# A change to a kernel

A Trainium2 kernel in Tile for eight cores. Each change is traced through the code before it is run; then its result is given, and at the end why.

## The inputs

From the reference program:

~~~python
D_MODEL = 2048
BATCH = 1
SEQ = 256
DEPTH = 2
N_MEM = 256
EPS = 1e-6
N_EVEN = (DEPTH + 1) // 2
N_ODD = DEPTH // 2
SB_HEADS = 4
SB_HEAD_DIM = 256
SB_WIDTH = SB_HEADS * SB_HEAD_DIM
SB_BLOCK = 128
SB_MASK_VALUE = -1e4
POOL_WINDOWS = (2, 4, 8, 16)
POOL_GROUPS = len(POOL_WINDOWS)
POOL_WIDTH = D_MODEL - SB_WIDTH
POOL_GROUP_DIM = POOL_WIDTH // POOL_GROUPS
EVEN_IN = 3 * SB_WIDTH + POOL_WIDTH
GLA_HEADS = 4
GLA_KEY_DIM = D_MODEL // 2
GLA_VAL_DIM = D_MODEL
GLA_HK = GLA_KEY_DIM // GLA_HEADS
GLA_HV = GLA_VAL_DIM // GLA_HEADS
GLA_GATE_RANK = 16
GLA_GATE_NORMALIZER = 16.0
GLA_CHUNK = 64
ODD_IN = 2 * GLA_KEY_DIM + 2 * GLA_VAL_DIM + GLA_GATE_RANK
X_HEADS = 4
X_HEAD_DIM = D_MODEL // X_HEADS
D_FF = -(-8 * D_MODEL // (3 * 256)) * 256
kernel_name = "stickbreak_pool_gla_hybrid_trunk"
F32 = jnp.float32
_drawn_inputs = setup_float32
def setup_float32(seed: int = 0) -> dict:
    key = jax.random.key(0)
    ks = jax.random.split(key, 20)
    def nrm(k, shape, fan_in):
        return jax.random.normal(k, shape, F32) * (fan_in ** -0.5)
    D = D_MODEL
    return {
        "x": jax.random.normal(ks[0], (BATCH, SEQ, D), F32),
        "mem": jax.random.normal(ks[1], (BATCH, N_MEM, D), F32),
        "norms": 1.0 + 0.1 * jax.random.normal(ks[2], (DEPTH, 6, D), F32),
        "mem_norm": 1.0 + 0.1 * jax.random.normal(ks[3], (D,), F32),
        "even_w_in": nrm(ks[4], (N_EVEN, D, EVEN_IN), D),
        "pool_w": nrm(ks[5], (N_EVEN, POOL_GROUPS, POOL_GROUP_DIM, POOL_GROUP_DIM), POOL_GROUP_DIM),
        "pool_scale": 1.0 + 0.1 * jax.random.normal(ks[6], (N_EVEN, POOL_WIDTH), F32),
        "even_w_out": nrm(ks[7], (N_EVEN, D, D), D),
        "odd_w_in": nrm(ks[8], (N_ODD, D, ODD_IN), D),
        "gla_gate_w": nrm(ks[9], (N_ODD, GLA_GATE_RANK, GLA_KEY_DIM), GLA_GATE_RANK),
        "gla_gate_b": 0.1 * jax.random.normal(ks[10], (N_ODD, GLA_KEY_DIM), F32),
        "gla_gnorm": 1.0 + 0.1 * jax.random.normal(ks[11], (N_ODD, GLA_HV), F32),
        "odd_w_out": nrm(ks[12], (N_ODD, GLA_VAL_DIM, D), GLA_VAL_DIM),
        "xattn_wq": nrm(ks[13], (DEPTH, D, D), D),
        "xattn_wk": nrm(ks[14], (DEPTH, D, D), D),
        "xattn_wv": nrm(ks[15], (DEPTH, D, D), D),
        "xattn_wo": nrm(ks[16], (DEPTH, D, D), D),
        "ffn_w_gate": nrm(ks[17], (DEPTH, D, D_FF), D),
        "ffn_w_up": nrm(ks[18], (DEPTH, D, D_FF), D),
        "ffn_w_down": nrm(ks[19], (DEPTH, D_FF, D), D_FF),
    }
def setup_float32(seed=0):
    import zlib
    import numpy as np
    out = dict(_drawn_inputs(seed))
    spreads = {}
    factors = {}
    for name, (base, spread) in spreads.items():
        noise = np.random.default_rng([zlib.crc32(name.encode()), seed]).standard_normal(out[name].shape)
        drawn = base * np.exp(spread * noise) if base else spread * noise
        out[name] = __import__('jax').numpy.asarray(drawn.astype(out[name].dtype))
    for name, factor in factors.items():
        out[name] = (out[name] * factor).astype(out[name].dtype)
    return out
def setup_inputs():
    return {k: jnp.asarray(v).astype(jnp.bfloat16) for k, v in setup_float32(0).items()}
~~~

## The kernel

This version passes the check below. Parts that the changes do not touch are left out, as marked.

~~~python
import numpy as np
import concourse.bass as bass
from concourse import mybir
from concourse.replica_groups import get_cc_xor_peer_info
ALL = ("core_a", "core_b", "hbm")
BF = mybir.dt.bfloat16
F32 = mybir.dt.float32
ACTF = mybir.ActivationFunctionType
OP = mybir.AluOpType
ET = mybir.EngineType
D = 2048
EPS = 1e-6
GROUPS = [list(range(8))]
NEG = -1e4
NSLOT = 14
AHEAD = 1.2
SET = "natural_log_exp_and_others"
BIG = 3e38
def input_shard_spec():
    col = (None, None, ALL)
    return {
        "x": col,
        "mem": col,
        "norms": col,
        "mem_norm": (ALL,),
        "even_w_out": col,
        "odd_w_out": col,
        "gla_gate_w": col,
        "gla_gate_b": (None, ALL),
        "gla_gnorm": (None, "hbm"),
        "xattn_wq": col,
        "xattn_wk": col,
        "xattn_wv": col,
        "xattn_wo": col,
        "ffn_w_gate": col,
        "ffn_w_up": col,
        "ffn_w_down": (None, ALL, None),
    }
def _core_table():
# ... lines 40 to 42 left out
    for c in range(8):
# ... lines 44 to 50 left out
        t[c, :, 258:386] = s * band[128:, 128:]
    return t
def Y(lat=0.0, *need, bulk=False):
    return lat, need, bulk
def kernel(tc, ins, outs):
    Kernel(tc, ins, outs).run()
class Kernel:
    def __init__(self, tc, ins, outs):
        self.tc, self.nc, self.ins, self.out = tc, tc.nc, ins, outs[0]
    def bc(self, dst, src, pattern, kind="repeat"):
        sem = self.sems.pop(0)
        inc = self.cc.remote_dma_broadcast_einops(dst, src, remote_sem=sem, **{kind: pattern})
        self.cc.wait_inc(sem, inc, acquire=[dst])
    def p2p(self, dst_of, src, acquire, own=False):
        sem = self.sems.pop(0)
        for arm in self.tc.SwitchCoreId([ET.Pool], n=128):
            par = arm.logical & 1
            p = get_cc_xor_peer_info(arm.logical, 1)
            self.cc.remote_dma(dst_of(par), src, remote_sem=sem, pid=p.peer_pid, routing_id=p.peer_routing_id, dma_engine_mask=p.peer_dma_mask)
            if own:
                self.cc.remote_dma(dst_of(par), src, remote_sem=sem, pid=arm.pa.pnc, routing_id=arm.pa.rid, dma_engine_mask=0xFFFF)
        self.cc.wait_inc(sem, 32 if own else 16, acquire=acquire)
    def bank(self):
        return self.pacc.tile([128, 512], F32, name="acc", tag="acc")
    def small(self, shape, dt=F32):
        return self.psm.tile(shape, dt, name="psm", tag="psm")
    SHARED = {(256, F32): ("f1", 8), (256, BF): ("b1", 6), (128, F32): ("fh", 6)}
    OWN = {"gr", "hsrc0", "hsrc1", "ssrc0", "ssrc1", "gss0", "gss1", "kt", "vt"}
    def wt(self, shape, name, dt=BF, bufs=2):
        n = int(np.prod(shape[1:]))
        own = name in self.OWN or (n, dt) not in self.SHARED or shape[0] != 128
        if own:
            return self.wk.tile(shape, dt, name=name, tag=name, bufs=bufs)
        tag, nb = self.SHARED[(n, dt)]
        return self.wk.tile(shape, dt, name=name, tag=tag, bufs=nb)
    def rep_b(self, ap, n):
        return ap.unsqueeze(1).to_broadcast([128, n, ap.shape[-1]])
    def mm(self, out, lhsT, rhs, start, stop):
        n = int(np.prod(rhs.shape[1:]))
        self.clock += n * (0.00208 if rhs.dtype == F32 else 0.00052)
        return self.nc.tensor.matmul(out, lhsT, rhs, start=start, stop=stop, skip_group_check=True)
    def run(self):
        tc, nc = self.tc, self.nc
        with (
            tc.sbuf_pool(name="const", bufs=1) as self.cp,
            tc.sbuf_pool(name="wts", bufs=1) as self.wp,
            tc.sbuf_pool(name="work", bufs=2) as self.wk,
            tc.tile_pool(name="pacc", bufs=4, space=bass.MemoryType.PSUM) as self.pacc,
            tc.tile_pool(name="psm", bufs=4, space=bass.MemoryType.PSUM) as self.psm,
# ... lines 100 to 105 left out
    def buffers(self):
        cp = self.cp
        self.shared = []
        def sh(shape, name, dt=BF):
            t = cp.tile(shape, dt, name=name)
            self.shared.append(t)
            return t
        self.hG = [sh([128, 8, 2, 128], f"hG{t}") for t in range(2)]
        self.oG = [sh([128, 8, 2, 128], f"oG{t}") for t in range(2)]
        flat = [o[:].rearrange("p r j f -> p (r j f)") for o in self.oG]
        self.rG = [[f[:, 1024 * j:1024 * j + 1024].rearrange("p (r f) -> p r f", r=8) for j in range(2)] for f in flat]
        self.mG = sh([128, 8, 2, 256], "mG")
        self.stG = [[sh([8, 128], f"stG{t}{g}", F32) for g in range(2)] for t in range(2)]
        self.stM = sh([8, 256], "stM", F32)
# ... lines 120 to 125 left out
    def consts(self):
        nc, cp, ins = self.nc, self.cp, self.ins
        g = nc.gpsimd
        self.ident = cp.tile([128, 128], BF, name="ident")
        g.memset(self.ident[:], 1.0)
        g.affine_select(out=self.ident[:], in_=self.ident[:], pattern=[[-1, 128]], compare_op=OP.is_equal, fill=0.0, base=0, channel_multiplier=1)
        self.ones_c = cp.tile([128, 1], BF, name="ones_c")
        g.memset(self.ones_c[:], 1.0)
        self.ones8 = cp.tile([8, 128], F32, name="ones8")
        g.memset(self.ones8[:], 1.0 / D)
        self.ones1 = cp.tile([1, 128], F32, name="ones1")
        g.memset(self.ones1[:], 1.0 / 512)
        self.eps = cp.tile([128, 1], F32, name="eps")
        g.memset(self.eps[:], EPS)
        self.onesf = cp.tile([128, 128], F32, name="onesf")
        g.memset(self.onesf[:], 1.0)
        self.tri = cp.tile([128, 128], F32, name="tri")
        g.affine_select(out=self.tri[:], in_=self.onesf[:], pattern=[[-1, 128]], compare_op=OP.is_ge, fill=0.0, base=0, channel_multiplier=1)
        self.cap = cp.tile([128, 256], F32, name="cap")
        g.memset(self.cap[:], BIG)
        g.affine_select(out=self.cap[:, 128:256], in_=self.cap[:, 128:256], pattern=[[1, 128]], compare_op=OP.is_gt, fill=NEG, base=0, channel_multiplier=-1)
        self.caus = cp.tile([128, 256], F32, name="caus")
        g.memset(self.caus[:], 1.0)
        g.affine_select(out=self.caus[:, 128:256], in_=self.caus[:, 128:256], pattern=[[1, 128]], compare_op=OP.is_ge, fill=0.0, base=0, channel_multiplier=-1)
        self.rst = cp.tile([128, 128], F32, name="rst")
        g.memset(self.rst[:], 1.0)
        g.memset(self.rst[:, 0:1], 0.0)
        g.memset(self.rst[:, 64:65], 0.0)
    def load_small(self):
        nc, cp, ins = self.nc, self.cp, self.ins
        pid = nc.sync.partition_id()
        self.pid = pid
        self.dmas = []
        self.arrive = {}
        self.loaded = 0.0
        self.xin = cp.tile([128, 2, 256], BF, name="xin")
        nc.sync.dma_start(out=self.xin[:], in_=ins["x"][0].rearrange("(t p) c -> p t c", p=128))
        rows = cp.tile([38, 128], BF, name="rows")
        nc.sync.dma_start(out=rows[0:24, :], in_=ins["norms"].rearrange("l i (j p) -> (l i j) p", p=128))
        nc.sync.dma_start(out=rows[24:26, :], in_=ins["mem_norm"].rearrange("(j p) -> j p", p=128))
        nc.sync.dma_start(out=rows[26:28, :], in_=ins["gla_gnorm"].rearrange("o (j p) -> (o j) p", p=128))
        nc.sync.dma_start(out=rows[28:29, :], in_=ins["gla_gate_b"][:, :])
        nc.sync.dma_start(out=rows[29:37, :], in_=ins["pool_scale"].rearrange("o (j p) -> (o j) p", p=128))
        self.rows = rows
        self.memin = cp.tile([128, 2, 256], BF, name="memin")
        nc.sync.dma_start(out=self.memin[:], in_=ins["mem"][0].rearrange("(t p) c -> p t c", p=128))
        table = nc.inline_tensor(_core_table())
        self.ctab = cp.tile([128, 386], F32, name="ctab")
        nc.sync.dma_start(out=self.ctab[:], in_=table[bass.ds(pid, 1), :, :].rearrange("o p f -> (o p) f"))
    def slot(self, name):
        return self.wp.tile([128, 2048], BF, name=name, tag="w", bufs=NSLOT)
    def wdma(self, out, in_):
        d = self.nc.sync.dma_start(out=out, in_=in_)
        mb = int(np.prod(out.shape)) * 2 / 2**20
        left = AHEAD
        for prev, pmb in reversed(self.dmas):
            left -= pmb
            if left < 0:
                info = mybir.DependencyInfo(mybir.DependencyClass.Sync, mybir.DependencyReason.DATA)
                self.tc.add_manual_dep(d.ins, prev.ins.name, info, reason="few loads in flight")
                break
        self.dmas.append((d, mb))
        self.loaded += mb
    def eta(self):
        return 4.0 + 3.9 * self.loaded
    def load_w(self, name, src, n=256):
        per = 2048 // n
        res = []
        v = src.rearrange("(j p) c -> p j c", p=128)
        for i in range(16 // per):
            t = self.slot(f"{name}_{i}")[:].rearrange("p (j c) -> p j c", c=n)
            self.wdma(t, v[:, i * per:(i + 1) * per, :])
            res.append(t)
        self.arrive[name] = self.eta()
        return lambda k: res[k // per][:, k % per, :]
    def load_in0(self):
        off = (self.pid % 2) * 1024 + (self.pid // 2) * 256
        src = self.ins["even_w_in"][0]
        wa, self.win0v = [self.load_w(f"win0{i}", src[:, bass.ds(off + 2048 * i, 256)]) for i in range(2)]
        self.win0 = lambda k, c: wa(k)[:, 128 * c:128 * c + 128]
    def load_in1(self):
        nc, pid = self.nc, self.pid
        src = self.ins["odd_w_in"][0]
        self.w1a = self.cp.tile([128, 16, 16], BF, name="w1a")
        self.wdma(self.w1a[:], src[:, 6144:6160].rearrange("(j p) c -> p j c", p=128))
        self.gw = self.cp.tile([16, 128], BF, name="gw")
        nc.sync.dma_start(out=self.gw[:], in_=self.ins["gla_gate_w"][0])
        self.w1k = self.load_w("w1k", src[:, bass.ds(pid * 128 + 1024, 128)], 128)
        self.w1q = self.load_w("w1q", src[:, bass.ds(pid * 128, 128)], 128)
        self.w1v = self.load_w("w1v", src[:, bass.ds(pid * 256 + 2048, 256)])
        self.w1r = self.load_w("w1r", src[:, bass.ds(pid * 256 + 4096, 256)])
    def xw(self, which, l):
        return self.load_w(f"w{which}{l}", self.ins["xattn_w" + which][l])
    def load_ffn(self, l):
        nc, ins = self.nc, self.ins
        gs = []
        for i in range(8):
            t = self.wp.tile([128, 2, 1408], BF, name=f"wgu{i}", tag="gu", bufs=8)
            rs = slice(256 * i, 256 * i + 256)
            self.wdma(t[:, :, 0:704], ins["ffn_w_gate"][l, rs, :].rearrange("(j p) c -> p j c", p=128))
            self.wdma(t[:, :, 704:1408], ins["ffn_w_up"][l, rs, :].rearrange("(j p) c -> p j c", p=128))
            gs.append(t)
            self.arrive[f"gu{l}{i}"] = self.eta()
        wd = []
        for i in range(6):
            t = self.slot(f"wd{i}")
            if i == 0:
                self.wdma(t[64:128, :], ins["ffn_w_down"][l, 0:64, :])
                self.wdma(t[0:64, :], ins["ffn_w_down"][l, 0:64, :])
            else:
                self.wdma(t[:], ins["ffn_w_down"][l, 128 * i - 64:128 * i + 64, :])
            wd.append(t)
        self.arrive[f"wd{l}"] = self.eta()
        return gs, wd
    def prologue(self):
        nc, cp = self.nc, self.cp
        nc.scalar.preload_act_table_set(SET)
        pc = self.small([128, 38], BF)
        nc.tensor.transpose(pc[:, 0:37], self.rows[0:37, :], self.ident[0:37, 0:37])
        self.cols = cp.tile([128, 38], F32, name="cols")
        nc.vector.tensor_copy(out=self.cols[:, 0:37], in_=pc[:, 0:37])
    def gcol(self, l, i, j):
        k = (l * 6 + i) * 2 + j
        return self.cols[:, k:k + 1]
    def stat_send(self, src_sq, dst, n=128, J=2):
        nc = self.nc
        row = self.small([1, n])
        for j in range(J):
            self.mm(row[:], self.ones_c[:], src_sq[:, j, :], j == 0, j == J - 1)
        rs = self.wt([1, n], f"srow{n}", F32)
        nc.vector.tensor_copy(out=rs[:], in_=row[:])
        self.bc(dst, rs[:], "R p f -> S (R p) f")
    def rstd(self, psum, n, name, bufs=2):
        nc = self.nc
        r = self.wt([128, n], name, F32, bufs)
        nc.scalar.activation(out=r[:], in_=psum, func=ACTF.Ln, bias=self.eps[:])
        nc.scalar.activation(out=r[:], in_=r[:], func=ACTF.Exp, scale=-0.5)
        return r
    def rep_stat(self, st, n, name, bufs=2):
        ps = self.small([128, n])
        self.mm(ps[:], self.ones8[:], st, True, True)
        return self.rstd(ps[:], n, name, bufs=bufs)
    def col_stat(self, st, name):
        ps = self.small([128, 1])
        self.mm(ps[:], st, self.ones8[:, 0:1], True, True)
        return self.rstd(ps[:], 1, name)
    def next_st(self, t):
        g = self.stgen[t] % 2
        self.stgen[t] += 1
        return self.stG[t][g]
    def send_h(self, t, h):
        self.bc(self.hG[t][:], h, "R p j f -> S p R j f")
    def start_x(self, t):
        nc = self.nc
        ps = self.small([128, 2, 128], BF)
        for j in range(2):
            nc.tensor.transpose(ps[:, j, :], self.xin[:, t, 128 * j:128 * j + 128], self.ident[:])
        xs = self.cp.tile([128, 2, 128], F32, name=f"xs{t}")
        h = self.wt([128, 2, 128], f"hsrc{t}")
        for j in range(2):
            nc.vector.tensor_scalar(out=h[:, j, :], in0=ps[:, j, :], scalar1=self.gcol(0, 0, j), scalar2=None, op0=OP.mult)
        self.send_h(t, h[:])
        sq = self.wt([128, 2, 128], "sq")
        nc.scalar.activation(out=sq[:], in_=ps[:], func=ACTF.Square)
        nc.vector.tensor_copy(out=xs[:], in_=ps[:])
        self.xs[t] = xs
        st = self.next_st(t)
        self.cur_st[t] = st
        return lambda: self.stat_send(sq, st[:])
    def hk(self, t, k):
        return self.hG[t][:, k // 2, k % 2, :]
    def start_mem(self):
        nc = self.nc
        mt = self.wt([128, 2, 256], "mt", bufs=1)
        sq = self.wt([128, 2, 256], "msq", bufs=1)
        for t in range(2):
            ps = self.small([128, 2, 128], BF)
            for j in range(2):
                nc.tensor.transpose(ps[:, j, :], self.memin[:, t, 128 * j:128 * j + 128], self.ident[:])
            nc.scalar.activation(out=sq[:, :, 128 * t:128 * t + 128], in_=ps[:], func=ACTF.Square)
            for j in range(2):
                nc.vector.tensor_scalar(out=mt[:, j, 128 * t:128 * t + 128], in0=ps[:, j, :], scalar1=self.cols[:, 24 + j:25 + j], scalar2=None, op0=OP.mult)
        self.bc(self.mG[:], mt[:], "R p j f -> S p R j f")
        self.stat_send(sq, self.stM[:], n=256)
    def mem_stat(self):
        nc = self.nc
        ps = self.small([128, 256])
        self.mm(ps[:], self.ones8[:], self.stM[:], True, True)
        self.rsm = self.cp.tile([128, 256], F32, name="rsm")
        nc.scalar.activation(out=self.rsm[:], in_=ps[:], func=ACTF.Ln, bias=self.eps[:])
        nc.scalar.activation(out=self.rsm[:], in_=self.rsm[:], func=ACTF.Exp, scale=-0.5)
        pc = self.small([128, 2])
        for i in range(2):
            self.mm(pc[:, i:i + 1], self.stM[:, 128 * i:128 * i + 128], self.ones8[:, 0:1], True, True)
        self.rsmc = self.cp.tile([128, 2], F32, name="rsmc")
        nc.scalar.activation(out=self.rsmc[:], in_=pc[:], func=ACTF.Ln, bias=self.eps[:])
        nc.scalar.activation(out=self.rsmc[:], in_=self.rsmc[:], func=ACTF.Exp, scale=-0.5)
    def filler(self):
        nc = self.nc
        yield Y(3.5)
        self.mem_stat()
        for l in range(2):
            w = self.W[f"wk{l}"]
            ps = self.bank()
            for c in range(2):
                for q in range(2):
                    yield Y(0, f"wk{l}", bulk=True)
                    for k in range(8 * q, 8 * q + 8):
                        self.mm(ps[:, 256 * c:256 * c + 256], w(k)[:, 128 * c:128 * c + 128], self.mG[:, k // 2, k % 2, :], k == 0, k == 15)
            kt = self.wt([128, 2, 256], "kt", bufs=2)
            nc.vector.tensor_tensor(out=kt[:], in0=ps[:].rearrange("p (c m) -> p c m", c=2), in1=self.rep_b(self.rsm[:], 2), op=OP.mult)
            self.kT[l] = kt
            self.event(f"kT{l}", 0.8)
            w = self.W[f"wv{l}"]
            ps = self.bank()
            for c in range(2):
                for q in range(2):
                    yield Y(0, f"wv{l}", bulk=True)
                    for k in range(8 * q, 8 * q + 8):
                        self.mm(ps[:, 256 * c:256 * c + 256], self.mG[:, k // 2, k % 2, 128 * c:128 * c + 128], w(k), k == 0, k == 15)
            v = self.wt([128, 2, 256], "vt", bufs=2)
            for c in range(2):
                nc.vector.tensor_scalar(out=v[:, c, :], in0=ps[:, 256 * c:256 * c + 256], scalar1=self.rsmc[:, c:c + 1], scalar2=None, op0=OP.mult)
            self.vm[l] = v
            self.event(f"vm{l}", 0.8)
            if l == 0:
                yield Y(0, "wout0", bulk=True)
                yield from self.fold_pool()
    def fold_pool(self):
        nc = self.nc
        pwT = self.wp.tile([128, 2048], BF, name="pwT")[:].rearrange("p (g a d) -> p g a d", g=4, a=2)
        for g in range(4):
            ps = self.small([128, 2, 256], BF)
            for a in range(2):
                for b in range(2):
                    nc.tensor.transpose(ps[:, b, 128 * a:128 * a + 128], self.pw[:, g, a, 128 * b:128 * b + 128], self.ident[:])
            for b in range(2):
                k = 29 + 2 * g + b
                nc.scalar.activation(out=pwT[:, g, b, :], in_=ps[:, b, :], func=ACTF.Copy, scale=self.cols[:, k:k + 1])
            if g % 2:
                yield Y(0.3, bulk=True)
        self.wpl = self.wp.tile([128, 2048], BF, name="wpl")[:].rearrange("p (g a d) -> p g a d", g=4, a=2)
        for g in range(4):
            ps = self.bank()
            for a in range(2):
                for b in range(2):
                    self.mm(ps[:, 256 * a:256 * a + 256], pwT[:, g, b, 128 * a:128 * a + 128], self.W["wout0"](8 + 2 * g + b), b == 0, b == 1)
            nc.vector.tensor_copy(out=self.wpl[:, g, :, :], in_=ps[:].rearrange("p (a n) -> p a n", a=2))
            if g % 2:
                if g == 3:
                    self.event("wpl", 0.8)
                yield Y(0, bulk=True)
    def finish(self, t, y, l, i, nxt):
        nc = self.nc
        xs = self.xs[t]
        sq = self.wt([128, 2, 128], "sq")
        nc.scalar.activation(out=sq[:], in_=y, func=ACTF.Square)
        yield Y(0.6)
        st = self.next_st(t)
        self.stat_send(sq, st[:])
        yg = self.wt([128, 2, 128], "yg", F32)
        for j in range(2):
            nc.scalar.activation(out=yg[:, j, :], in_=y[:, j, :], func=ACTF.Copy, scale=self.gcol(l, i, j))
        if nxt is not None:
            ygg = self.wt([128, 2, 128], "ygg", F32)
# ... lines 391 to 395 left out
        yield Y(1.7)
        rs = self.rep_stat(st[:], 128, "rsf")
        if nxt is not None:
            nc.vector.tensor_tensor(out=ygg[:], in0=ygg[:], in1=self.rep_b(rs[:], 2), op=OP.mult)
            h = self.wt([128, 2, 128], f"hsrc{t}")
            nc.vector.tensor_tensor(out=h[:], in0=ygg[:], in1=xg[:], op=OP.add)
            self.send_h(t, h[:])
        nc.vector.tensor_tensor(out=yg[:], in0=yg[:], in1=self.rep_b(rs[:], 2), op=OP.mult)
        if nxt is not None:
            nc.vector.tensor_tensor(out=xs[:], in0=xs[:], in1=yg[:], op=OP.add)
            sq2 = self.wt([128, 2, 128], "sq")
            nc.scalar.activation(out=sq2[:], in_=xs[:], func=ACTF.Square)
            yield Y(2.4)
# ... lines 409 to 411 left out
            yield Y(1.6)
        else:
            o = self.wt([128, 2, 128], "obf")
            nc.vector.tensor_tensor(out=o[:], in0=xs[:], in1=yg[:], op=OP.add)
            yield Y(1.6)
            ps = self.small([128, 256], BF)
            for j in range(2):
                nc.tensor.transpose(ps[:, 128 * j:128 * j + 128], o[:, j, :], self.ident[:])
            ob = self.wt([128, 256], "ob")
            nc.vector.tensor_copy(out=ob[:], in_=ps[:])
            self.bc(self.oG[t][:], ob[:].rearrange("p (j f) -> p j f", j=2), "R p j f -> S p R j f")
            nc.sync.dma_start(out=self.out[0, 128 * t:128 * t + 128, :], in_=self.oG[t][:].rearrange("p r j f -> p (r j f)"))
    def send_o(self, t, o):
        self.bc(self.oG[t][:], o[:], "R p j f -> S p R j f")
    def out_proj(self, t, w):
        ps = self.small([128, 2, 128])
        for c in range(2):
            for k in range(16):
                self.mm(ps[:, c, :], w(k)[:, 128 * c:128 * c + 128], self.oG[t][:, k // 2, k % 2, :], k == 0, k == 15)
        return ps[:]
    def even(self, t):
        nc = self.nc
        yield Y(2.0, "win00", "win01")
        st = self.cur_st[t]
        ps = self.small([128, 2, 128])
        for c in range(2):
            for k in range(16):
                self.mm(ps[:, c, :], self.win0(k, c), self.hk(t, k), k == 0, k == 15)
        rs = self.rep_stat(st[:], 128, "rsp")
        rs1 = self.col_stat(st[:], "rs1")
        A = self.wt([128, 2, 128], "A")
        nc.vector.tensor_tensor(out=A[:], in0=ps[:], in1=self.rep_b(rs[:], 2), op=OP.mult)
        self.p2p(lambda par: self.qk[t][:, par, :, :], A[:], [self.qk[t][:]], own=True)
        pv = self.small([128, 256])
        for k in range(16):
            self.mm(pv[:], self.hk(t, k), self.win0v(k), k == 0, k == 15)
        V = self.cp.tile([128, 256], BF, name=f"V{t}")
# ... lines 449 to 453 left out
        W = 128 * nb
# ... lines 455 to 462 left out
        nc.scalar.activation(out=az[:, 0:W], in_=z[:, 0:W], func=ACTF.Abs)
        nc.scalar.activation(out=az[:, 0:W], in_=az[:, 0:W], func=ACTF.Exp, scale=-1.0)
        nc.scalar.activation(out=az[:, 0:W], in_=az[:, 0:W], func=ACTF.Ln, bias=1.0)
        sp = self.wt([128, 256], "sp", F32)
# ... lines 467 to 488 left out
        self.send_o(t, o)
        yield Y(2.4, "wout0", "wpl")
        def w0(k):
            r, j = k // 2, k % 2
            return self.W["wout0"](r + j) if r % 2 == 0 else self.wpl[:, r // 2, j, :]
        y = self.out_proj(t, w0)
        yield from self.finish(t, y, 0, 1, (0, 2))
    def xattn(self, t, l):
        nc = self.nc
        yield Y(0, f"wq{l}", f"kT{l}")
        wq = self.W[f"wq{l}"]
        ps = self.small([128, 2, 128])
        for c in range(2):
            for k in range(16):
                self.mm(ps[:, c, :], wq(k)[:, 128 * c:128 * c + 128], self.hk(t, k), k == 0, k == 15)
        rs = self.rep_stat(self.cur_st[t][:], 128, "rsp")
        q = self.wt([128, 2, 128], "q")
        nc.vector.scalar_tensor_tensor(out=q[:], in0=ps[:], scalar=512.0 ** -0.5, in1=self.rep_b(rs[:], 2), op0=OP.mult, op1=OP.mult)
        yield Y(1.2)
        s = self.small([128, 256])
        for c in range(2):
            self.mm(s[:], q[:, c, :], self.kT[l][:, c, :], c == 0, c == 1)
        ssrc = self.wt([128, 256], f"ssrc{t}", F32, 1)
        nc.vector.tensor_copy(out=ssrc[:], in_=s[:])
        self.p2p(lambda par: self.xS[t][:], ssrc[:], [self.xS[t][:]])
        nc.vector.tensor_tensor(out=ssrc[:], in0=ssrc[:], in1=self.xS[t][:], op=OP.add)
        nm = self.wt([128, 1], "nm", F32)
        nc.vector.tensor_reduce(out=nm[:], in_=ssrc[:], axis=mybir.AxisListType.X, op=OP.max, negate=True)
        den = self.wt([128, 1], "den", F32)
        p = self.wt([128, 256], "p", F32)
        nc.scalar.activation(out=p[:], in_=ssrc[:], func=ACTF.Exp, bias=nm[:], accum_out=den[:])
        nc.vector.reciprocal(out=den[:], in_=den[:])
        pb = self.wt([128, 256], "pb")
        nc.vector.tensor_scalar(out=pb[:], in0=p[:], scalar1=den[:], scalar2=None, op0=OP.mult)
        yield Y(3.8, f"vm{l}")
        pt = self.small([128, 256], BF)
        for j in range(2):
            nc.tensor.transpose(pt[:, 128 * j:128 * j + 128], pb[:, 128 * j:128 * j + 128], self.ident[:])
        pT = self.wt([128, 2, 128], "pT")
        nc.vector.tensor_copy(out=pT[:], in_=pt[:].rearrange("p (j f) -> p j f", j=2))
        yield Y(0.5)
        po = self.small([128, 2, 128])
        for c in range(2):
            for b in range(2):
                self.mm(po[:, c, :], self.vm[l][:, b, 128 * c:128 * c + 128], pT[:, b, :], b == 0, b == 1)
        o = self.wt([128, 2, 128], "osrc")
        nc.vector.tensor_copy(out=o[:], in_=po[:])
        self.send_o(t, o)
        yield Y(2.4, f"wo{l}")
        y = self.out_proj(t, self.W[f"wo{l}"])
        yield from self.finish(t, y, l, 3, (l, 4))
    def ffn(self, t, l):
        nc = self.nc
        yield Y(0, f"gu{l}0", *([f"up{l}"] if t else []))
        wg, wd = self.W[f"gu{l}"], self.W[f"wd{l}"]
        rs = self.rep_stat(self.cur_st[t][:], 128, "rsff")
        banks = [self.bank() for _ in range(3)]
        for jg in range(8):
# ... lines 547 to 552 left out
        T = self.wt([128, 6, 128], "ffT", F32, 1)
        V = self.wt([128, 6, 128], "ffV", F32, 1)
        S = self.wt([128, 6, 128], "ffS", BF, 1)
# ... lines 556 to 558 left out
        nc.vector.memset(S[0:64, 0, :], 0.0)
        nc.vector.tensor_tensor(out=T[:, 0:4, :], in0=v[0], in1=self.rep_b(rs[:], 4), op=OP.mult)
        nc.vector.tensor_tensor(out=T[:, 4:6, :], in0=v[1][:, 0:2, :], in1=self.rep_b(rs[:], 2), op=OP.mult)
        nc.scalar.activation(out=S[64:128, 0:4, :], in_=T[0:64, 0:4, :], func=ACTF.Silu)
        nc.scalar.activation(out=S[0:64, 1:5, :], in_=T[64:128, 0:4, :], func=ACTF.Silu)
        nc.scalar.activation(out=S[64:128, 4:6, :], in_=T[0:64, 4:6, :], func=ACTF.Silu)
        nc.scalar.activation(out=S[0:64, 5, :], in_=T[64:128, 4, :], func=ACTF.Silu)
        nc.scalar.preload_act_table_set(SET)
        nc.vector.tensor_tensor(out=V[:, 0:3, :], in0=v[1][:, 1:4, :], in1=self.rep_b(rs[:], 3), op=OP.mult)
        nc.vector.tensor_tensor(out=V[:, 3:6, :], in0=v[2][:, 0:3, :], in1=self.rep_b(rs[:], 3), op=OP.mult)
        nc.vector.tensor_tensor(out=act[:, 0:4, :], in0=V[:, 0:4, :], in1=S[:, 0:4, :], op=OP.mult)
        nc.vector.tensor_tensor(out=act[:, 4:6, :], in0=V[:, 4:6, :], in1=S[:, 4:6, :], op=OP.mult)
        yield Y(4.5, f"wd{l}")
        for j in range(2):
            src = self.wt([128, 8, 128], f"a2a{j}", bufs=1)
            for half in range(2):
                ps = self.bank()
                for s in range(4):
                    ct = 2 * (4 * half + s) + j
                    for k in range(6):
                        self.mm(ps[:, 128 * s:128 * s + 128], wd[k][:, 128 * ct:128 * ct + 128], act[:, k, :], k == 0, k == 5)
                dst = src[:, 4 * half:4 * half + 4, :]
                pv = ps[:].rearrange("p (s q) -> p s q", s=4)
                if half == 0:
                    nc.scalar.activation(out=dst, in_=pv, func=ACTF.Copy)
                    yield Y(0, bulk=True)
                else:
                    nc.vector.tensor_copy(out=dst, in_=pv)
            self.bc(self.rG[t][j], src[:], "R p S f -> S p R f", kind="rearrange")
            if j == 0:
                yield Y(0, bulk=True)
        yield Y(2.6)
        ps = self.small([128, 2, 128])
        for j in range(2):
            for r in range(8):
                self.mm(ps[:, j, :], self.ident[:], self.rG[t][j][:, r, :], r == 0, r == 7)
        yield from self.finish(t, ps[:], l, 5, (1, 0) if l == 0 else None)
    def odd(self, t):
        nc = self.nc
# ... lines 598 to 600 left out
        for k in range(16):
            self.mm(pa[:], self.w1a[:, k, :], self.hk(t, k), k == 0, k == 15)
        rs = self.rep_stat(st[:], 128, "rsp")
        rs1 = self.col_stat(st[:], "rs1")
        a = self.wt([16, 128], "ga")
        nc.vector.tensor_tensor(out=a[:], in0=pa[:], in1=rs[0:16, :], op=OP.mult)
        pqk = self.small([128, 2, 128])
        for i, w in enumerate((self.w1k, self.w1q)):
# ... lines 609 to 612 left out
        u = self.wt([128, 128], "gu", F32)
        nc.vector.tensor_scalar(out=u[:], in0=pg[:], scalar1=self.cols[:, 28:29], scalar2=-1.0, op0=OP.add, op1=OP.mult)
        e = self.wt([128, 128], "ge", F32)
        nc.scalar.activation(out=e[:], in_=u[:], func=ACTF.Abs)
        nc.scalar.activation(out=e[:], in_=e[:], func=ACTF.Exp, scale=-1.0)
        nc.scalar.activation(out=e[:], in_=e[:], func=ACTF.Ln, bias=1.0)
        qk = self.wt([128, 2, 128], "gqk", F32)
        nc.vector.tensor_tensor(out=qk[:], in0=pqk[:], in1=self.rep_b(rs[:], 2), op=OP.mult)
        kk, qq = qk[:, 0, :], qk[:, 1, :]
        nc.vector.scalar_tensor_tensor(out=u[:], in0=u[:], scalar=0.0, in1=e[:], op0=OP.max, op1=OP.add)
# ... lines 623 to 627 left out
        E = self.wt([128, 4, 128], "gE", F32, 1)
        G = {}
        for nm, src, i in (("qi", qq, 0), ("ki", kk, 1), ("ks", kk, 3), ("qx", qq, 2)):
            for n in range(2):
# ... lines 632 to 634 left out
                elif i == 1:
                    nc.scalar.activation(out=E[:, 1, ns], in_=b[:, ns], func=ACTF.Exp, scale=-1.0, bias=b[:, 64 * n + 32:64 * n + 33])
                elif i == 3:
                    nc.scalar.activation(out=E[:, 3, ns], in_=b[:, ns], func=ACTF.Exp, scale=-1.0, bias=b[:, 64 * n + 63:64 * n + 64])
            if i == 2:
                nc.scalar.activation(out=E[:, 2, :], in_=b[:], func=ACTF.Exp)
            o = self.wt([128, 128], "g" + nm + str(t), bufs=1)
            if nm[0] == "q":
                nc.vector.scalar_tensor_tensor(out=o[:], in0=src, scalar=1.0 / 16, in1=E[:, i, :], op0=OP.mult, op1=OP.mult)
            else:
                nc.vector.tensor_tensor(out=o[:], in0=src, in1=E[:, i, :], op=OP.mult)
            G[nm] = o
# ... lines 647 to 650 left out
        if t == 1:
            P = self.gla[0]
            kc = self.wt([128, 128], "gkc", bufs=1)
            nc.vector.tensor_scalar(out=kc[:, 0:64], in0=P["ks"][:, 0:64], scalar1=P["dec"][:, 1:2], scalar2=None, op0=OP.mult)
            nc.vector.tensor_copy(out=kc[:, 64:128], in_=P["ks"][:, 64:128])
            qc = self.wt([128, 128], "gqc", bufs=1)
            nc.vector.tensor_copy(out=qc[:, 0:64], in_=G["qx"][:, 0:64])
            nc.vector.tensor_scalar(out=qc[:, 64:128], in0=G["qx"][:, 64:128], scalar1=dec[:, 0:1], scalar2=None, op0=OP.mult)
# ... lines 659 to 663 left out
        V = self.cp.tile([128, 256], BF, name=f"gv{t}")
# ... lines 665 to 672 left out
        ps = self.small([128, 256])
# ... lines 674 to 678 left out
            self.mm(ps[:, 0:128], kc[:], qc[:], True, True)
        ss = self.wt([128, 256], f"gss{t}", F32, 1)
        nc.gpsimd.memset(ss[64:128, o0:o0 + 64], 0.0)
        if t == 1:
            nc.vector.tensor_copy(out=ss[:, 0:128], in_=ps[:, 0:128])
        nc.vector.tensor_copy(out=ss[0:64, o0:o0 + 128], in_=ps[0:64, o0:o0 + 128])
        nc.vector.tensor_copy(out=ss[64:128, o0 + 64:o0 + 128], in_=ps[64:128, o0 + 64:o0 + 128])
        W = 128 * (t + 1)
        self.p2p(lambda par: self.gS[t][:], ss[:, 0:W], [self.gS[t][:]])
        r = self.wt([128, 2, 128], "gr", F32)
        nc.vector.tensor_tensor(out=r[:], in0=pr[:], in1=self.rep_b(rs[:], 2), op=OP.mult)
        sg = self.wt([128, 2, 128], "gsg", F32)
        nc.scalar.activation(out=sg[:], in_=r[:], func=ACTF.Exp, scale=-1.0)
        nc.vector.tensor_scalar(out=sg[:], in0=sg[:], scalar1=1.0, scalar2=None, op0=OP.add)
        nc.vector.reciprocal(out=sg[:], in_=sg[:])
        for c in range(2):
            nc.vector.scalar_tensor_tensor(out=r[:, c, :], in0=r[:, c, :], scalar=self.cols[:, 26 + c:27 + c], in1=sg[:, c, :], op0=OP.mult, op1=OP.mult)
        sm = self.wt([128, 256], "gsm", F32)
        nc.vector.tensor_tensor(out=sm[:, 0:W], in0=ss[:, 0:W], in1=self.gS[t][:], op=OP.add)
        sb = self.wt([128, 256], "gsb")
        nc.vector.tensor_tensor(out=sb[:, 0:W], in0=sm[:, 0:W], in1=self.caus[:, 256 - W:256], op=OP.mult)
        yield Y(3.6)
        po = self.small([128, 2, 128])
        for c in range(2):
            for i in range(t + 1):
                self.mm(po[:, c, :], self.gla[i]["v"][:, 128 * c:128 * c + 128], sb[:, 128 * i:128 * i + 128], i == 0, i == t)
        sq = self.wt([128, 2, 128], "sq")
        nc.scalar.activation(out=sq[:], in_=po[:], func=ACTF.Square)
        og = self.wt([128, 2, 128], "og", F32)
        yield Y(0.6)
        row = self.small([1, 128])
        for j in range(2):
            self.mm(row[:], self.ones_c[:], sq[:, j, :], j == 0, j == 1)
        rw = self.wt([1, 128], f"orow{t}", F32, 1)
        nc.vector.tensor_copy(out=rw[:], in_=row[:])
        self.p2p(lambda par: self.oS[t][:], rw[:], [self.oS[t][:]])
        nc.vector.tensor_tensor(out=og[:], in0=po[:], in1=r[:], op=OP.mult)
        yield Y(1.6)
        rep = self.small([128, 128])
# ... lines 718 to 726 left out
    def half(self, t):
        for l in range(2):
            yield from (self.even(t), self.odd(t))[l]
            yield from self.xattn(t, l)
            yield from self.ffn(t, l)
    def event(self, name, lat):
        self.arrive[name] = self.clock + lat
# ... lines 734 to 751 left out
            try:
                lat, s[2], s[3] = next(s[0])
                s[1] = self.clock + lat
            except StopIteration:
                live.remove(s)
    def body(self):
        self.xs, self.cur_st, self.gla, self.kT, self.vm, self.Vt, self.W = {}, {}, {}, {}, {}, {}, {}
        self.clock = 5.0
        self.load_small()
        self.consts()
        W = self.W
        self.load_in0()
        W["wk0"], W["wv0"] = self.xw("k", 0), self.xw("v", 0)
        self.pw = self.slot("pw")[:].rearrange("p (g a d) -> p g a d", g=4, a=2)
        self.wdma(self.pw, self.ins["pool_w"][0].rearrange("g (a p) d -> p g a d", p=128))
        W["wout0"] = self.load_w("wout0", self.ins["even_w_out"][0])
        W["wq0"], W["wo0"] = self.xw("q", 0), self.xw("o", 0)
        W["gu0"], W["wd0"] = self.load_ffn(0)
        self.load_in1()
        W["wk1"], W["wv1"] = self.xw("k", 1), self.xw("v", 1)
        W["wout1"] = self.load_w("wout1", self.ins["odd_w_out"][0])
        W["wq1"], W["wo1"] = self.xw("q", 1), self.xw("o", 1)
        W["gu1"], W["wd1"] = self.load_ffn(1)
        self.prologue()
        a = self.start_x(0)
        a()
        b = self.start_x(1)
        b()
        self.start_mem()
        self.drive([self.half(0), self.half(1), self.filler()])
~~~

## The check

Each version is built for the chip and then run in the instruction-level simulator with its race detector on. The run must end, and the outputs must be finite and agree with the reference within bounds. A version can fail by a data race, a semaphore race, a deadlock, NaN or inf, wrong values, a read of memory that it has not written, or a refusal by the build. The simulator fills memory that was never written with NaN and refuses most reads of bytes that still belong to an earlier tile. Tile gives a tile its slot at its first write; tiles of one tag take their slots in the order in which the code first writes them, while other ready work may be reordered; a deadlock over slots is found when the kernel is built.

## Change 1, to the kernel above

~~~diff
--- before.py
+++ after.py
@@ -12,7 +12,7 @@
 EPS = 1e-6
 GROUPS = [list(range(8))]
 NEG = -1e4
-NSLOT = 14
+NSLOT = 40
 AHEAD = 1.2
 SET = "natural_log_exp_and_others"
 BIG = 3e38
~~~

### Trace

1. The diff has one hunk: `NSLOT = 14` becomes `NSLOT = 40`. The constant is read in one printed place, `slot`: `return self.wp.tile([128, 2048], BF, name=name, tag="w", bufs=NSLOT)`. It touches the tag "w" of the SBUF pool "wts" only. No PSUM bank, semaphore, shape or index carries the constant.

2. Size of one slot. A tile `[128, 2048]` in BF holds 2048 × 2 = 4096 bytes per partition. The old tag took 14 × 4096 = 57344 bytes, or 56 KiB. The new tag takes 40 × 4096 = 163840 bytes, or 160 KiB. Growth is 104 KiB per partition, so a space sum is needed.

3. Would fewer than 40 slots ever be claimed? Count the tiles of tag "w" in `body` order.
   - `load_in0` makes two `load_w` calls with n=256, per = 8, so 2 tiles each: 4.
   - `wk0`, `wv0` bring the count to 8, `pw` to 9, `wout0` to 11, `wq0` and `wo0` to 15.
   - `load_ffn(0)` takes 6 for `wd`: 21.
   - `load_in1`: `w1k` and `w1q` use n=128, per = 16, 1 tile each; `w1v` and `w1r` 2 each: 27.
   - `wk1`, `wv1`: 31; `wout1`: 33; `wq1`, `wo1`: 37; `wd1`: 43.

   With 43 tiles for 40 slots, every slot has a tile, so no reading of the pool trims the 160 KiB.

4. The rest of the pool "wts". `load_ffn` has `t = self.wp.tile([128, 2, 1408], BF, name=f"wgu{i}", tag="gu", bufs=8)`: 2 × 1408 × 2 = 5632 bytes, times 8 = 45056. `pwT` and `wpl` are each `self.wp.tile([128, 2048], BF, ...)` under their own tags: 4096 each, 8192 together. Pool total: 163840 + 45056 + 8192 = 217088 bytes = 212 KiB.

5. What is the limit? The Trainium skill's SBUF page gives 224 KiB active per partition on trn2, with about 208 KiB usable after the 16 KiB descriptor scratch. That is about 212,800 bytes usable, and the pool "wts" alone is about 4,300 bytes above it. This margin is within 5 KiB, so the other pools have to be added.

6. Pool "const", bufs=1, printed tiles only.
   - `hG`: 2 × 8·2·128·2 = 2 × 4096 = 8192. `oG`: 8192. `mG`: 8·2·256·2 = 8192. Sum 24576.
   - `stG`: 4 × 512 = 2048; `stM`: 1024. A tile on 8 partitions still takes its bytes on all partitions. Sum 27648.
   - `cap` and `caus`: 1024 each; `tri`, `onesf`, `rst`: 512 each; `ctab`: 1544; `xin` and `memin`: 1024 each. Sum 27648 + 7176 = 34824.
   - `xs0`, `xs1`, `rsm`: 1024 each, sum 37896.

   217088 + 37896 = 254984 bytes, about 249 KiB. That is above even the full 229376 bytes of active SRAM, so the exact size of the scratch does not matter.

7. Pool "work" adds more. `SHARED` gives ("f1", 8) at 1024 bytes = 8192, ("b1", 6) at 512 = 3072, and ("fh", 6) at 512 = 3072. `ffT` and `ffV` are 6·128·4 = 3072 each, and `a2a0` and `a2a1` 2048 each. That is at least 24576 further bytes, for about 273 KiB. With NSLOT at 14 the same items come to 273 − 104 = 169 KiB, which is consistent with a version that fits.

8. Could pools overlap in time and share bytes? The printed `with` opens "const", "wts" and "work" together in `run`, and `body` uses all three through to the end. Lines 100 to 105 are left out, but they cannot shrink pools already opened with these tags. Pool "wts" and the shared buffers in "const" are live together: `hG` is read while `W` slots feed the matmuls.

9. Ordering with more slots: the throttle in `wdma` goes by `AHEAD`, not `NSLOT`, and more slots only remove waits on releases. No new slot cycle follows from a larger count. This never comes to matter if allocation fails first.

10. Weighing: the only fault found is space, and it is certain on every schedule, since at least 273 KiB per partition is asked of about 208. It is met during allocation, before anything is simulated. The forecast is that the build will refuse the kernel for lack of SBUF.

Verdict before the run: the build refuses it (chance of passing: 2 in 100).

### Result

The version was refused by the build.

~~~text
ValueError: Not enough space for pool "wts" with 212 kb per partition, max_allocated=0 in MemoryType.SB. There was 159.8125 kb per partition left
Pool allocated at kernel.py:121
~~~

## Why change 1 failed

Another version passed the same check. Against the failing version (the hunks that bear on the fault; 16 others are left out):

~~~diff
--- before.py
+++ after.py
@@ -12,8 +12,8 @@
 EPS = 1e-6
 GROUPS = [list(range(8))]
 NEG = -1e4
-NSLOT = 40
-AHEAD = 1.2
+NSLOT = 14
+AHEAD = 0.6
 SET = "natural_log_exp_and_others"
 BIG = 3e38
 def input_shard_spec():
~~~

The cause is `NSLOT = 40`, used as `tag="w", bufs=NSLOT` in `slot`. Each `[128, 2048]` BF tile takes 4096 bytes per partition, so the tag asks for 160 KiB. Eight "gu" tiles of 2 × 1408 × 2 = 5632 bytes add 44 KiB, and `pwT` and `wpl` add 8 KiB. The sum is 212 KiB, exactly the size in the message.

The message gives 159.8125 KiB left, so the pool is 52.1875 KiB short. The 40 slots alone, 163840 bytes against 163648 left, already miss by 192 bytes. The rule that decides the case comes from the message: a pool must fit in what is left per partition. Against the roughly 208 KiB that the Trainium skill's SBUF page calls usable, about 48 KiB was already taken, likely by "const", which the `with` opens first; the message does not name the holder.

The repair's `NSLOT = 14` brings tag "w" down to 56 KiB and cures the fault. At 14 slots the old pool would be 108 KiB, which is what the original passing kernel had, so the other repair lines are not needed for this refusal.

On a chip. The build refuses this version, so no program exists and nothing reaches a chip.

The trace in hindsight. Steps 2 to 5 decided it: 163840 + 45056 + 8192 = 217088 bytes, the message's 212 KiB, found about 4,300 bytes above the usable SBUF. The recount gives 43 tiles in tag "w", 37896 bytes for the listed "const" tiles, 24576 for the listed "work" tiles, and about 273 KiB together.

The "const" list is only a lower bound: it omits printed tiles such as `ident`, `V` and `w1a`, besides the lines left out. The result agrees with step 8: only 159.8125 KiB was open to "wts", so about 48 KiB of the usable SBUF was held elsewhere and not lent to it. Step 9, on ordering with more slots, stays not run, because the build stopped before any program existed.

To carry over. When a change raises the `bufs` of a pool tag, multiply tile bytes by the new count, add the pool's other tags, and compare the sum with what the other open pools leave per partition.
